# A change to a kernel

A Trainium2 kernel in Tile for eight cores. Each change is traced through the code before it is run; then its result is given, and at the end why.

## The inputs

From the reference program:

~~~python
D_MODEL = 1024
BATCH = 1
SEQ = 256
DEPTH = 4
MEM_LEN = 256
N_MIXERS = 3
MIX_W = 3 * D_MODEL // 4
XATTN_HEADS = 4
XATTN_W = D_MODEL - MIX_W
XATTN_HD = XATTN_W // XATTN_HEADS
DA_HD = 64
DA_HEADS = MIX_W // (2 * DA_HD)
Q_BLOCK = 128
N_BUCKETS = 32
MAX_DISTANCE = 128
HG_DK = 128
HG_HEADS = MIX_W // HG_DK
HG_DV = MIX_W // HG_HEADS
HG_CHUNK = 64
CONV_W = 3
D_FF = ((8 * D_MODEL // 3 + 255) // 256) * 256
LN_EPS = 1e-5
ALPHA = (2 * DEPTH) ** 0.25
BETA = (8 * DEPTH) ** -0.25
N_ATTN = (DEPTH + 2) // 3
N_HGRN = (DEPTH + 1) // 3
N_CONV = DEPTH // 3
ATTN_IN = 3 * MIX_W + XATTN_W
HGRN_IN = 5 * MIX_W + XATTN_W
CONV_IN = 3 * MIX_W + XATTN_W
kernel_name = 'hybrid_diffattn_hgrn2_shortconv_encoder'
_drawn_inputs = setup_float32
def setup_float32(seed: int = 0) -> dict:
    key = jax.random.key(0)
    ks = jax.random.split(key, 18)
    def nrm(k, shape, scale):
        return jax.random.normal(k, shape, jnp.float32) * scale
    return {
        'x': nrm(ks[0], (BATCH, SEQ, D_MODEL), 1.0),
        'mem': nrm(ks[1], (BATCH, MEM_LEN, D_MODEL), 1.0),
        'rel_bias': nrm(ks[2], (N_BUCKETS, DA_HEADS), 0.5),
        'attn_w_in': nrm(ks[3], (N_ATTN, D_MODEL, ATTN_IN), D_MODEL ** -0.5),
        'attn_lambda': nrm(ks[4], (N_ATTN, 4, DA_HD), 0.1),
        'attn_subln': 1.0 + nrm(ks[5], (N_ATTN, 2 * DA_HD), 0.02),
        'hgrn_w_in': nrm(ks[6], (N_HGRN, D_MODEL, HGRN_IN), D_MODEL ** -0.5),
        'hgrn_lower_bound': 1.0 + nrm(ks[7], (DEPTH, 2, MIX_W), 0.1),
        'hgrn_norm': 1.0 + nrm(ks[8], (N_HGRN, MIX_W), 0.02),
        'conv_w_in': nrm(ks[9], (N_CONV, D_MODEL, CONV_IN), D_MODEL ** -0.5),
        'conv_w': nrm(ks[10], (N_CONV, CONV_W, MIX_W), CONV_W ** -0.5),
        'mem_w_kv': nrm(ks[11], (DEPTH, D_MODEL, 2 * XATTN_W), D_MODEL ** -0.5),
        'w_o': nrm(ks[12], (DEPTH, D_MODEL, D_MODEL), BETA * D_MODEL ** -0.5),
        'ln_gain': 1.0 + nrm(ks[13], (DEPTH, 2, D_MODEL), 0.02),
        'ln_bias': nrm(ks[14], (DEPTH, 2, D_MODEL), 0.02),
        'ffn_w_up': nrm(ks[15], (DEPTH, D_MODEL, 2 * D_FF), D_MODEL ** -0.5),
        'ffn_conv': nrm(ks[16], (DEPTH, CONV_W, 2 * D_FF), CONV_W ** -0.5),
        'ffn_w_down': nrm(ks[17], (DEPTH, D_FF, D_MODEL), BETA * D_FF ** -0.5),
    }
def setup_float32(seed=0):
    import zlib
    import numpy as np
    out = dict(_drawn_inputs(seed))
    spreads = {}
    factors = {'attn_subln': 8.0, 'hgrn_lower_bound': 8.0, 'hgrn_norm': 25.421}
    for name, (base, spread) in spreads.items():
        noise = np.random.default_rng([zlib.crc32(name.encode()), seed]).standard_normal(out[name].shape)
        drawn = base * np.exp(spread * noise) if base else spread * noise
        out[name] = __import__('jax').numpy.asarray(drawn.astype(out[name].dtype))
    for name, factor in factors.items():
        out[name] = (out[name] * factor).astype(out[name].dtype)
    return out
def setup_inputs():
    return {k: jnp.asarray(v).astype(jnp.bfloat16) for k, v in setup_float32(0).items()}
~~~

## The kernel

This version passes the check below. Parts that the changes do not touch are left out, as marked.

~~~python
import math
import numpy as np
import ml_dtypes
import concourse.bass as bass
from concourse import mybir
BF = mybir.dt.bfloat16
F32 = mybir.dt.float32
A = mybir.AluOpType
AF = mybir.ActivationFunctionType
X = mybir.AxisListType.X
ALL = ("core_a", "core_b", "hbm")
GROUPS = [list(range(8))]
ALPHA = 8.0 ** 0.25
EPS = 1e-5
KINDS = [0, 1, 2, 0]
# ... lines 16 to 23 left out
def _onehot_rel():
    rel = np.arange(511) - 255
    n = np.abs(rel)
    nf = np.maximum(n, 1).astype(np.float32)
    large = 8 + (np.log(nf / np.float32(8)) / np.float32(math.log(16.0)) * np.float32(8)).astype(np.int32)
    large = np.minimum(large, 15)
    b = np.where(rel > 0, 16, 0) + np.where(n < 8, n, large)
    oh = np.zeros((32, 512), np.float32)
    oh[b, np.arange(511)] = 1.0
    return oh
# ... lines 34 to 93 left out
def kernel(tc, ins, outs):
    nc = tc.nc
    ve, se, te, gp, sy = nc.vector, nc.scalar, nc.tensor, nc.gpsimd, nc.sync
    pid = sy.partition_id()
    hd = pid % 6
    out = outs[0]
    ins = {k: v[tuple(slice(None) for _ in v.shape)] for k, v in ins.items()}
    from contextlib import ExitStack
    ET = mybir.EngineType
    with ExitStack() as st:
        pool = st.enter_context(tc.sbuf_pool(name="sb", bufs=1))
        pp = st.enter_context(tc.psum_pool(name="ps", bufs=1))
        dp = st.enter_context(tc.tile_pool(name="dr", bufs=1, space=bass.MemoryType.DRAM))
        st.enter_context(tc.manual_schedule(engines={ET.PE, ET.DVE, ET.Activation}))
        cnt = [0]
        def T(shape, dt=BF, tag=None, bufs=None, name=None):
            cnt[0] += 1
            kw = {}
            if tag is not None:
                kw["tag"] = tag
                if bufs is not None:
                    kw["bufs"] = bufs
# ... lines 116 to 125 stand in the diff
            eng.dma_start(out=s[:], in_=t[:])
            return s
        def dep(ins_, after, cls):
            if after is not None:
                tc.add_manual_dep(ins_.ins, after.ins.name,
                                  mybir.DependencyInfo(cls, mybir.DependencyReason.DATA), reason="order")
            return ins_
        def load(out_, in_, after=None, eng=sy, **kw):
            return dep(eng.dma_start(out=out_, in_=in_, **kw), after, mybir.DependencyClass.Sync)
# ... lines 135 to 137 left out
        gp_hd = gp_pid % 6
        se.preload_act_table_set(LNEXP)
# ... lines 140 to 151 stand in the diff
        wup = [None] * 4
        wdn = [None] * 4
        def load_win(l, after=None):
            kind = KINDS[l]
            src = ins[("attn_w_in", "hgrn_w_in", "conv_w_in")[kind]][l // 3]
# ... lines 157 to 166 stand in the diff
        def load_win_all(l, after=None):
            blk, xblk, nb = load_win(l, after)
            for j in range(nb):
                blk(j)
            xblk()
        def load_wo(l, after=None):
            wo[l] = T([128, 6, 128], tag="wo", bufs=2)
            load(wo[l][:], ins["w_o"][l, 0:768, :].rearrange("(r p) c -> p r c", p=128), after)
            wox[l] = T([128, 2, 128], tag="wox", bufs=2)
            load(wox[l][:], ins["w_o"][l, 768:1024, :].rearrange("(p a) c -> p a c", a=2), after)
        def load_up(l, after=None):
            wup[l] = T([128, 8, 704], tag="wup", bufs=2)
            for j in range(2):
                load(wup[l][:, :, j * 352:(j + 1) * 352],
                     ins["ffn_w_up"][l, :, bass.ds(pid * 352 + j * 2816, 352)].rearrange("(k p) c -> p k c", p=128), after)
        def load_dn(l, after=None):
            wdn[l] = T([128, 8, 3, 128], tag="wdn", bufs=1)
            src = ins["ffn_w_down"][l].rearrange("(r q) c -> q r c", r=8)
            load(wdn[l][:, :, 0:2, :], src[0:256].rearrange("(p i) r c -> p r i c", i=2), after)
            load(wdn[l][0:96, :, 2, :], src[256:352], after)
# ... lines 187 to 195 stand in the diff
        csel = T([128, 4, 96])
        se.dma_start(out=rows[0:8], in_=ins["ln_gain"].rearrange("l j c -> (l j) c")[:, bass.ds(sep * 128, 128)])
        se.dma_start(out=rows[8:16], in_=ins["ln_bias"].rearrange("l j c -> (l j) c")[:, bass.ds(sep * 128, 128)])
        se.dma_start(out=rows[16:24], in_=ins["hgrn_lower_bound"].rearrange("l j c -> (l j) c")[:, bass.ds(sep_hd * 128, 128)])
        se.dma_start(out=rows[24:25], in_=ins["hgrn_norm"][:, bass.ds(sep_hd * 128, 128)])
        se.dma_start(out=rows[25:27], in_=ins["attn_subln"])
# ... lines 202 to 219 stand in the diff
        ve.memset(onesel[:], 0.0)
        ve.memset(onesel[:, 1:2], 1.0 / 1024)
        oneb = T([128, 3])
        ve.tensor_copy(oneb[:], onesel[:])
# ... lines 224 to 235 left out
        msr = T([33, 256])
        gp.memset(msr[:], 0.0)
        up = T([128, 6, 258], name="upad")
# ... lines 239 to 285 stand in the diff
            ve.tensor_tensor(var[:], p[:, 256:512], msq[:], A.subtract)
# ... lines 287 to 299 stand in the diff
                te.matmul(p[:, b:b + 1], lhsT=rstd[0:1, b * 128:(b + 1) * 128], rhs=one11[:], start=True, stop=True)
# ... lines 301 to 310 stand in the diff
                return r, None
            rg = T([128, 256], F32, tag="resg", bufs=2)
            ve.tensor_scalar(rg[:], r[:], prm[:, idx + 1:idx + 2], None, A.mult)
            return r, rg
        def main_t(dst, w, c0, c1, z, first, last):
            for k in range(8):
                m = te.matmul(dst, lhsT=w[:, k, c0:c1], rhs=z[:, k], start=(first and k == 0), stop=(last and k == 7))
                if k == 0:
                    m0 = m
            return m0
        def corr_t(dst, c0, c1, corr, last=True):
# ... lines 322 to 325 left out
        def corr_r(dst, c0, c1, corr, b, last=True):
            te.matmul(dst, lhsT=msr[:, b * 128:(b + 1) * 128], rhs=corr[:, c0:c1], start=False, stop=last)
        def scaled(dst, src, rstd, s=1.0):
# ... lines 329 to 334 left out
        class XA:
            def __init__(self, l):
                self.l = l
# ... lines 338 to 352 left out
            def dg(self):
                rs = T([128, 2], F32, tag="xrs", bufs=1)
                ve.reciprocal(rs[:], self.sm[:])
                self.d = T([128, 2, 128], tag="xdg", bufs=1)
                for b in range(2):
                    ve.tensor_scalar(self.d[:, b], ident, rs[:, b:b + 1], None, A.mult)
            def wt(self):
                self.wp = PS()
                for k in range(2):
                    for b in range(2):
                        te.matmul(self.wp[:, k * 256 + b * 128:k * 256 + (b + 1) * 128], lhsT=self.pr[:, b, k * 128:(k + 1) * 128],
                                  rhs=self.d[:, b], start=True, stop=True)
            def cp(self):
                self.w = T([128, 2, 256], tag="xwt", bufs=1)
                ve.tensor_copy(self.w[:, 0], self.wp[:, 0:256])
                se.copy(self.w[:, 1], self.wp[:, 256:512])
            def o(self):
# ... lines 370 to 379 stand in the diff
            return sq
        def rms_mm(sq):
            p = PS()
            te.matmul(p[:, 0:256], lhsT=ones_e[:], rhs=sq[:], start=True, stop=True)
            return p
        def rms_fin(p, e):
            ln = T([128, 256], F32, tag="oln", bufs=1)
            se.activation(ln[:], p[:, 0:256], AF.Ln, bias=eps1[:, e:e + 1])
# ... lines 388 to 401 stand in the diff
            for b in range(2):
                main_r(vp[:, b * 128:(b + 1) * 128], w, 256, 384, z, b, b == 0 or not has, not has)
# ... lines 404 to 410 stand in the diff
                    corr_r(vp[:, b * 128:(b + 1) * 128], 256, 384, corr, b, b == 1)
                corr_t(xp[0:64, 0:256], 384, 448, corr)
                rc = rstd_cols(rstd)
# ... lines 414 to 421 left out
            xa = XA(l)
# ... lines 423 to 437 left out
            for m in range(2):
# ... lines 439 to 442 left out
                for b in range(2):
                    se.activation(pr[:, b], ss[m][:, b * 256:(b + 1) * 256], AF.Exp, bias=nm[:, b:b + 1], accum_out=sms[:, m, b:b + 1])
                prs.append(pr)
# ... lines 446 to 453 stand in the diff
                ve.reciprocal(rs[:, m], sms[:, m])
# ... lines 455 to 463 left out
                                  rhs=dgs[:, m, b], start=(m == 0), stop=(m == 1))
# ... lines 465 to 476 stand in the diff
            rp = rms_mm(sq)
            if early_x:
                xa.o()
# ... lines 480 to 492 stand in the diff
            ps2 = PS()
            main_t(ps2[:, 0:256], w, 128, 256, z, True, False)
            sp = stats_pick(tot)
# ... lines 496 to 502 stand in the diff
            corr_t(gbp[:, 0:256], 0, 128, corr)
# ... lines 504 to 509 stand in the diff
            xa.ex()
# ... lines 511 to 520 left out
            ve.tensor_scalar(t[:], cpad[:, 0:256], prm[:, 27:28], None, A.mult)
            ve.scalar_tensor_tensor(t[:], cpad[:, 1:257], prm[:, 28:29], t[:], A.mult, A.add)
# ... lines 523 to 532 stand in the diff
                for k in range(8):
                    m = te.matmul(fz[b][:, 0:256], lhsT=z[:, k, b * 128:(b + 1) * 128], rhs=w[:, k, 384:640], start=(k == 0), stop=False)
                    if b == 0 and k == 0:
                        m0 = m
            sp = stats_pick(tot)
            qg = PS()
            main_t(qg[:, 0:256], w, 0, 128, z, True, False)
# ... lines 540 to 546 stand in the diff
            corr_t(qg[:, 0:256], 0, 128, corr, False)
            corr_t(qg[:, 256:512], 256, 384, corr)
            corr_t(ixp[0:64, 256:512], 640, 704, corr)
# ... lines 550 to 561 left out
            xa = XA(l)
            qr = T([128, 2, 256], F32, tag="hq", bufs=1)
            ve.tensor_tensor(qr[:], qg[:].rearrange("p (a t) -> p a t", a=2), rstd[:, None, :].to_broadcast([128, 2, 256]), A.mult)
            qc = T([128, 2, 256], F32, tag="hqc", bufs=1)
# ... lines 566 to 571 left out
            for b in range(2):
# ... lines 573 to 581 stand in the diff
                ve.tensor_tensor(kk[:, b], lb1, u[:, b], A.subtract)
            pt = PT()
# ... lines 584 to 586 left out
            E = T([128, 2, 2, 7, 128], tag="hE", bufs=1)
            eps_ = []
            def emm(d, b):
# ... lines 590 to 593 left out
                te.matmul(p[:, 128:512], lhsT=lft, rhs=gmat[:, g0 + 256:g0 + 640], start=True, stop=True)
                p2 = PS()
                te.matmul(p2[:, 0:384], lhsT=lft, rhs=gmat[:, g0 + 640:g0 + 1024], start=True, stop=True)
# ... lines 597 to 604 stand in the diff
            ve.tensor_tensor(qs[:], qr[:, 0], qc[:, 0], A.mult)
# ... lines 606 to 612 stand in the diff
                for b, src in ((0, lo), (1, hi)):
                    ve.tensor_copy(QK[:, d, b, 0], src[:, b * 128:(b + 1) * 128])
                for lvl, h in ((1, 64), (2, 32), (3, 16), (4, 8)):
                    for half, src in ((0, lo), (1, hi)):
                        ve.tensor_copy(QK[:, d, :, lvl].rearrange("p b (n u h) -> p b u n h", u=2, h=h)[:, :, half],
                                       src.rearrange("p (b n u h) -> p b u n h", b=2, u=2, h=h)[:, :, half])
# ... lines 619 to 650 stand in the diff
                            hi = slice(n * 2 * h + h, (n + 1) * 2 * h)
                            s_, t_ = (lo, hi) if d == 0 else (hi, lo)
# ... lines 653 to 664 stand in the diff
            ds_ = T([128, 2, 32], F32, tag="hds", bufs=1)
# ... lines 666 to 690 stand in the diff
            for b in range(2):
                pt = PT()
                for k in range(8):
                    s = src[:, b, k::8] if major else src[:, b, k * 128:(k + 1) * 128]
                    te.transpose(pt[:, k * 128:(k + 1) * 128], s, ident)
                (ve.tensor_copy if b == 0 else se.copy)(dst[:, :, b * 128:(b + 1) * 128],
# ... lines 697 to 703 stand in the diff
        gp.dma_start(out=bvd[:], in_=bv[:])
        biasT = T([128, 2, 256])
        base = bvd[:]
        for b in range(2):
            src = bass.AP(base.tensor, base.offset + 128 - 128 * b, [[1, 128], [1, 256]])
            gp.dma_start(out=biasT[:, b, :], in_=src)
# ... lines 710 to 724 stand in the diff
            h = (l % 2) * 64
            kv = kvall[:, l // 2]
            p = PS()
# ... lines 728 to 735 left out
        prm = T([128, 32], F32)
# ... lines 737 to 741 left out
        res0 = T([128, 256], F32, tag="res", bufs=2)
        resg0 = T([128, 256], F32, tag="resg", bufs=2)
# ... lines 744 to 775 left out
        def params_hgrn():
# ... lines 777 to 791 left out
            for j in range(4):
                dg = T([128, 128], F32, tag="lbd", bufs=2)
# ... lines 794 to 796 left out
        def mk_diag(l):
            dg = T([128, 3, 2, 3, 128], tag="diag", bufs=1)
            for i in range(3):
                pc = 96 if i == 2 else 128
                for j in range(2):
                    for t in range(3):
                        c = j * 12 + l * 3 + t
                        ve.tensor_scalar(dg[0:pc, i, j, t], ident[0:pc], cvT[0:pc, i, c:c + 1], None, A.mult)
# ... lines 805 to 811 stand in the diff
            oall = T([128, 8, 256], tag="oall", bufs=2)
# ... lines 813 to 858 stand in the diff
            def sls(i):
                return [slice(j * 352 + i, j * 352 + 256, 2) if i < 2 else slice(j * 352 + 256, j * 352 + 352) for j in range(2)]
            def up_main(i):
                pc = 96 if i == 2 else 128
# ... lines 863 to 871 left out
            def up_corr(i):
                pc = 96 if i == 2 else 128
                for j in range(2):
                    d = pus[i][0:pc, j * 256:(j + 1) * 256]
                    te.matmul(d, lhsT=corr_u[:, sls(i)[j]], rhs=msr[:], start=False, stop=(j == 1))
                for j in range(2):
                    d = pus[i][0:pc, j * 256:(j + 1) * 256]
                    ve.tensor_tensor(up[0:pc, i * 2 + j, 1:257], d, rstd[0:pc], A.mult)
            def up_conv(i):
                pc = 96 if i == 2 else 128
                pv = PS()
                for j in range(2):
                    for t in range(3):
                        te.matmul(pv[0:pc, j * 256:(j + 1) * 256], lhsT=dg[0:pc, i, j, t, 0:pc], rhs=up[0:pc, i * 2 + j, t:t + 256],
                                  start=(t == 0), stop=(t == 2))
# ... lines 887 to 943 stand in the diff
~~~

## The check

Each version is built for the chip and then run in the instruction-level simulator with its race detector on. The run must end, and the outputs must be finite and agree with the reference within bounds. A version can fail by a data race, a semaphore race, a deadlock, NaN or inf, wrong values, a read of memory that it has not written, or a refusal by the build. The simulator fills memory that was never written with NaN and refuses most reads of bytes that still belong to an earlier tile. Tile gives a tile its slot at its first write; tiles of one tag take their slots in the order in which the code first writes them, while other ready work may be reordered; a deadlock over slots is found when the kernel is built.

## Change 1, to the kernel above

~~~diff
--- before.py
+++ after.py
@@ -116,10 +116,14 @@
             return pool.tile(shape, dt, name=name or f"t{cnt[0]}", **kw)
         def PS(shape=(128, 512)):
             cnt[0] += 1
-            return pp.tile(list(shape), F32, name=f"p{cnt[0]}", tag="b", bufs=6)
+            return pp.tile(list(shape), F32, name=f"p{cnt[0]}", tag="b", bufs=7)
         def PT():
             cnt[0] += 1
-            return pp.tile([128, 1024], BF, name=f"q{cnt[0]}", tag="bt", bufs=2)
+            return pp.tile([128, 1024], BF, name=f"q{cnt[0]}", tag="b", bufs=7)
+        junk = pp.tile([128, 512], F32, name="junk")
+        def keep_warm(ns):
+            for _ in range(int(ns / 187 + 0.5)):
+                te.matmul(junk[:, 0:448], lhsT=cpk[:, 0:128], rhs=cpk[:], start=True, stop=True)
         def const(arr, name, dt=BF, eng=gp):
             t = nc.inline_tensor(arr.astype(LB) if dt == BF else arr.astype(np.float32), name=name)
             s = T(list(arr.shape), dt, name="c_" + name)
@@ -140,12 +144,12 @@
         xmin = T([128, 2, 2, 1024], tag="big", bufs=2)
         xin, memin = xmin[:, 0], xmin[:, 1]
         eye = np.eye(128, dtype=np.float32)
+        cpk = const(np.concatenate([eye, eye[::-1], _diag_masks()], 1), "cpk", eng=sy)
         load(xin, ins["x"][0].rearrange("(b p) c -> p b c", p=128))
-        cpk = const(np.concatenate([eye, eye[::-1], _diag_masks()], 1), "cpk", eng=se)
         ident, anti, dmask = cpk[:, 0:128], cpk[:, 128:256], cpk[:, 256:448]
         relcol = T([32, 1])
         gp.dma_start(out=relcol[:], in_=ins["rel_bias"][:, bass.ds(gp_hd, 1)], allow_slow_non_contiguous=True)
-        oneh = const(_onehot_rel(), "onehot", eng=se)
+        oneh = const(_onehot_rel(), "onehot", eng=sy)
         win = [None] * 4
         wo = [None] * 4
         wox = [None] * 4
@@ -157,10 +161,10 @@
             nb = 5 if kind == 1 else 3
             w = T([128, 8, nb * 128 + 64], tag="win", bufs=2)
             win[l] = w
-            def blk(j):
+            def blk(j, after=after):
                 load(w[:, :, j * 128:(j + 1) * 128],
                      src[:, bass.ds(hd * 128 + j * 768, 128)].rearrange("(k p) c -> p k c", p=128), after)
-            def xblk():
+            def xblk(after=after):
                 load(w[:, :, nb * 128:],
                      src[:, bass.ds((pid // 2) * 64 + nb * 768, 64)].rearrange("(k p) c -> p k c", p=128), after)
             return blk, xblk, nb
@@ -187,9 +191,9 @@
         load(memin, ins["mem"][0].rearrange("(b p) c -> p b c", p=128))
         wkv = T([128, 4, 8, 64], tag="oall", bufs=2)
         load(wkv[:], ins["mem_w_kv"].rearrange("l (p k) c -> p l k c", k=8))
-        blk, xblk, _ = load_win(0)
-        blk(0)
-        blk(1)
+        blk0 = load_win(0)
+        blk0[0](0)
+        blk0[0](1)
         rows = T([32, 128])
         ve.memset(rows[:], 0.0)
         coretab = nc.inline_tensor(_core_table().astype(LB), name="coretab")
@@ -202,18 +206,20 @@
         se.dma_start(out=rows[27:30], in_=ins["conv_w"][0][:, bass.ds(sep_hd * 128, 128)])
         lamrow = T([128, 2, 4, 64])
         se.dma_start(out=lamrow[:], in_=ins["attn_lambda"].rearrange("n a d -> (n a d)").partition_broadcast(128))
-        blk(2)
-        xblk()
-        load(csel[:], coretab[bass.ds(pid, 1)].rearrange("a p c -> p (a c)"))
-        load_wo(0)
         lnrows = T([16, 1024])
-        load(lnrows[0:8], ins["ln_gain"].rearrange("l j c -> (l j) c"))
-        load(lnrows[8:16], ins["ln_bias"].rearrange("l j c -> (l j) c"))
         cvrows = T([24, 352])
-        for j in range(2):
-            load(cvrows[j * 12:(j + 1) * 12],
-                 ins["ffn_conv"].rearrange("l t c -> (l t) c")[:, bass.ds(pid * 352 + j * 2816, 352)])
-        load_up(0)
+        def loads_1(after):
+            blk0[0](2, after)
+            blk0[1](after)
+            load(csel[:], coretab[bass.ds(pid, 1)].rearrange("a p c -> p (a c)"), after)
+        def loads_2(after):
+            load_wo(0, after)
+            load(lnrows[0:8], ins["ln_gain"].rearrange("l j c -> (l j) c"), after)
+            load(lnrows[8:16], ins["ln_bias"].rearrange("l j c -> (l j) c"), after)
+            for j in range(2):
+                load(cvrows[j * 12:(j + 1) * 12],
+                     ins["ffn_conv"].rearrange("l t c -> (l t) c")[:, bass.ds(pid * 352 + j * 2816, 352)], after)
+            load_up(0, after)
         gball = T([128, 7, 8, 33])
         gp.memset(gball[:], 0.0)
         onesel = T([128, 3], F32)
@@ -239,47 +245,70 @@
         gp.memset(up[:, :, 0:258:257], 0.0)
         cpad = T([128, 258], F32, tag="lamx")
         gp.memset(cpad[:], 0.0)
-        def allgather(dst, src, pattern="R p f -> S p R f", **kw):
-            with tc.collective(replica_groups=GROUPS, shared_outs=[dst], sems=1) as cc:
-                (recv,) = cc.sems
-                inc = cc.remote_dma_broadcast_einops(dst, src, remote_sem=recv, repeat=pattern, **kw)
-                cc.wait_inc(recv, inc, acquire=[dst])
-        def prep_weights(w, C, l, j):
+        class Gather:
+            def __init__(self, *dsts):
+                self.dsts = dsts
+                self.n = 0
+            def __enter__(self):
+                self.cm = tc.collective(replica_groups=GROUPS, shared_outs=list(self.dsts), sems=len(self.dsts))
+                self.cc = self.cm.__enter__()
+                self.incs = []
+                return self
+            def send(self, src, pattern="R p f -> S p R f", **kw):
+                i = len(self.incs)
+                self.incs.append(self.cc.remote_dma_broadcast_einops(self.dsts[i], src, remote_sem=self.cc.sems[i], repeat=pattern, **kw))
+            def __exit__(self, *a):
+                if a[0] is None:
+                    for i, inc in enumerate(self.incs):
+                        self.cc.wait_inc(self.cc.sems[i], inc, acquire=[self.dsts[i]])
+                return self.cm.__exit__(*a)
+        def prep_weights(w, C, l, j, between=None):
             corr = T([33, C], tag=f"corr{C}", bufs=2)
             g = gball[:, 2 * l + j]
-            for c0 in range(0, C, 512):
-                c1 = min(C, c0 + 512)
+            for c0, c1 in ((0, C),) if C <= 512 else ((512, C), (0, 512)):
+                if c0 == 0 and between is not None:
+                    between()
                 p = PS()
                 for k in range(8):
                     te.matmul(p[0:33, 0:c1 - c0], lhsT=g[:, k, :], rhs=w[:, k, c0:c1], start=(k == 0), stop=(k == 7))
                 se.copy(corr[:, c0:c1], p[0:33, 0:c1 - c0])
             return corr
-        def send_z(p, res, resg, idx):
+        def send_z(p, res, resg, idx, fill=None):
+            zown = T([128, 256], F32, tag="zown", bufs=2)
+            zs = T([128, 2, 256], tag="zs", bufs=2)
+            part = T([2, 256], F32, tag="part", bufs=2)
+            tot = T([16, 256], F32, tag="tot", bufs=2)
             z = None
             if resg is not None:
-                zb = T([128, 256], tag="zb", bufs=2)
-                ve.scalar_tensor_tensor(zb[:], p, prm[:, idx:idx + 1], resg[:], A.mult, A.add)
                 z = T([128, 8, 256], tag="z", bufs=2)
-                allgather(z[:], zb[:])
-            zown = T([128, 256], F32, tag="zown", bufs=2)
-            ve.tensor_tensor(zown[:], p, res[:], A.add)
-            zs = T([128, 2, 256], tag="zs", bufs=2)
-            se.activation(zs[:, 1], zown[:], AF.Square)
-            ve.tensor_copy(zs[:, 0], zown[:])
-            q = PS()
-            te.matmul(q[0:2, 0:256], lhsT=oneb[:, 1:3], rhs=zs[:, 0], start=True, stop=False)
-            te.matmul(q[0:2, 0:256], lhsT=oneb[:, 0:2], rhs=zs[:, 1], start=False, stop=True)
-            part = T([2, 256], F32, tag="part", bufs=2)
-            se.copy(part[:], q[0:2, 0:256])
-            tot = T([16, 256], F32, tag="tot", bufs=2)
-            allgather(tot[:], part[:], "R p f -> S (R p) f")
-            return z, zown, tot
+            with Gather(*([z[:]] if z is not None else []), tot[:]) as ga:
+                if z is not None:
+                    zb = T([128, 256], tag="zb", bufs=2)
+                    ve.scalar_tensor_tensor(zb[:], p, prm[:, idx:idx + 1], resg[:], A.mult, A.add)
+                    ga.send(zb[:])
+                ve.tensor_tensor(zown[:], p, res[:], A.add)
+                se.activation(zs[:, 1], zown[:], AF.Square)
+                ve.tensor_copy(zs[:, 0], zown[:])
+                def partials():
+                    q = PS()
+                    te.matmul(q[0:2, 0:256], lhsT=oneb[:, 1:3], rhs=zs[:, 0], start=True, stop=False)
+                    te.matmul(q[0:2, 0:256], lhsT=oneb[:, 0:2], rhs=zs[:, 1], start=False, stop=True)
+                    se.copy(part[:], q[0:2, 0:256])
+                    ga.send(part[:], "R p f -> S (R p) f")
+                r = None
+                if fill is None:
+                    keep_warm(1000)
+                    partials()
+                    keep_warm(1100)
+                else:
+                    r = fill(partials)
+            return z, zown, tot, r
         def stats_pick(tot):
             p = PS()
             for j in range(2):
                 te.matmul(p[:, j * 256:(j + 1) * 256], lhsT=pick[:, j], rhs=tot[:], start=True, stop=True)
             return p
-        def stats_rest(p):
+        def stats_rest(p, zown, msr_too=True):
             msq = T([128, 256], F32, tag="msq", bufs=1)
             se.activation(msq[:], p[:, 0:256], AF.Square)
             var = T([128, 256], F32, tag="var", bufs=1)
@@ -287,13 +316,14 @@
             ve.tensor_scalar(var[:], var[:], 0.0, None, A.max)
             lnv = T([128, 256], F32, tag="lnv", bufs=1)
             se.activation(lnv[:], var[:], AF.Ln, bias=eps1[:, 0:1])
-            ve.tensor_copy(msr[0:1], p[0:1, 0:256])
-            se.activation(msr[32:33], lnv[32:33], AF.Exp, scale=0.5)
+            if msr_too:
+                ve.tensor_copy(msr[0:1], p[0:1, 0:256])
+                se.activation(msr[32:33], lnv[32:33], AF.Exp, scale=0.5)
             rstd = T([128, 256], F32, tag="rstd", bufs=2)
             se.activation(rstd[:], lnv[:], AF.Exp, scale=-0.5)
-            mean = T([128, 256], F32, tag="mean", bufs=2)
-            se.copy(mean[:], p[:, 0:256])
-            return mean, rstd
+            zc = T([128, 256], F32, tag="mean", bufs=2)
+            ve.tensor_tensor(zc[:], zown[:], p[:, 0:256], A.subtract)
+            return zc, rstd
         def rstd_cols(rstd):
             p = PS()
             for b in range(2):
@@ -301,10 +331,9 @@
             rc = T([128, 2], F32, tag="rc", bufs=2)
             se.copy(rc[:], p[:, 0:2])
             return rc
-        def residual(zown, mean, rstd, idx):
+        def residual(zc, rstd, idx):
             t = T([128, 256], F32, tag="rt", bufs=2)
-            ve.tensor_tensor(t[:], zown[:], mean[:], A.subtract)
-            ve.tensor_tensor(t[:], t[:], rstd[:], A.mult)
+            ve.tensor_tensor(t[:], zc[:], rstd[:], A.mult)
             r = T([128, 256], F32, tag="res", bufs=2)
             ve.tensor_scalar(r[:], t[:], ag_own[:, idx:idx + 1], ag_own[:, 8 + idx:9 + idx], A.mult, A.add)
             if idx == 6:
@@ -370,10 +399,10 @@
                 self.op = PS()
                 for m in range(2):
                     te.matmul(self.op[0:32, 0:256], lhsT=vx[:, self.l, m, :], rhs=self.w[:, m], start=(m == 0), stop=(m == 1))
-            def fin(self, dst):
+            def fin(self, ga):
                 xo = T([32, 256], tag="xo", bufs=2)
                 se.copy(xo[:], self.op[0:32, 0:256])
-                allgather(dst, xo[:], "R (p a) f -> S (R p) a f", sizes={"a": 2, "p": 16})
+                ga.send(xo[:], "R (p a) f -> S (R p) a f", sizes={"a": 2, "p": 16})
         def rms_sq(oT):
             sq = T([128, 256], tag="osq", bufs=1)
             se.activation(sq[:], oT, AF.Square)
@@ -388,14 +417,14 @@
             r = T([128, 256], F32, tag="orstd", bufs=1)
             se.activation(r[:], ln[:], AF.Exp, scale=-0.5)
             return r
-        def da_phase(l, z, tot, corr, xall, oall, mid=None, early_x=True):
+        def da_phase(l, z, tot, zown, corr, xall, oall, early_x=True):
             n = l // 3
             w = win[l]
             has = tot is not None
             qk = PS()
             m0 = main_t(qk[:, 0:256], w, 0, 128, z, True, not has)
             main_t(qk[:, 256:512], w, 128, 256, z, not has, not has)
-            mean = rstd = rc = None
+            zc = rstd = rc = None
             if has:
                 sp = stats_pick(tot)
             vp = PS()
@@ -404,7 +433,8 @@
             xp = PS()
             main_t(xp[0:64, 0:256], w, 384, 448, z, True, not has)
             if has:
-                mean, rstd = stats_rest(sp)
+                zc, rstd = stats_rest(sp, zown)
+                keep_warm(700)
                 corr_t(qk[:, 256:512], 128, 256, corr, False)
                 corr_t(qk[:, 0:256], 0, 128, corr)
                 for b in range(2):
@@ -446,8 +476,7 @@
             if early_x:
                 xa.mx()
                 xa.ex()
-            if mid is not None:
-                mid()
+            keep_warm(2400)
             rs = T([128, 2, 2], F32, tag="rs", bufs=2)
             dgs = T([128, 2, 2, 128], tag="dgs", bufs=1)
             for m in range(2):
@@ -465,12 +494,14 @@
             wt = T([128, 2, 256], tag="wT", bufs=1)
             ve.tensor_copy(wt[:, 0], wp[:, 0:256])
             se.copy(wt[:, 1], wp[:, 256:512])
+            keep_warm(400)
+            o = PS()
+            for k in range(2):
+                te.matmul(o[:, 0:256], lhsT=v[:, k], rhs=wt[:, k], start=(k == 0), stop=(k == 1))
             if early_x:
                 xa.dg()
                 xa.wt()
-            o = PS()
-            for k in range(2):
-                te.matmul(o[:, 0:256], lhsT=v[:, k], rhs=wt[:, k], start=(k == 0), stop=(k == 1))
+            keep_warm(200)
             sq = rms_sq(o[:, 0:256])
             if early_x:
                 xa.cp()
@@ -480,13 +511,16 @@
             r = rms_fin(rp, 0)
             om = T([128, 256], tag="om", bufs=2)
             ve.scalar_tensor_tensor(om[:], o[:, 0:256], sub_s[:, n:n + 1], r[:], A.mult, A.mult)
-            if early_x:
-                xa.fin(xall)
-            allgather(oall, om[:])
             if not early_x:
-                return m0, mean, rstd, xa
-            return m0, mean, rstd, None
-        def conv_phase(l, z, tot, corr, xall, oall):
+                with Gather(oall) as ga:
+                    ga.send(om[:])
+                return m0, zc, rstd, xa
+            with Gather(xall, oall) as ga:
+                xa.fin(ga)
+                ga.send(om[:])
+            keep_warm(1500)
+            return m0, zc, rstd, None
+        def conv_phase(l, z, tot, zown, corr, xall, oall):
             w = win[l]
             xp = PS()
             m0 = main_t(xp[0:64, 0:256], w, 384, 448, z, True, False)
@@ -496,7 +530,8 @@
             main_t(ps2[:, 256:512], w, 256, 384, z, False, False)
             gbp = PS()
             main_t(gbp[:, 0:256], w, 0, 128, z, True, False)
-            mean, rstd = stats_rest(sp)
+            zc, rstd = stats_rest(sp, zown)
+            keep_warm(700)
             corr_t(xp[0:64, 0:256], 384, 448, corr)
             corr_t(ps2[:, 0:256], 128, 256, corr, False)
             corr_t(ps2[:, 256:512], 256, 384, corr)
@@ -504,6 +539,7 @@
             xa = XA(l)
             xa.q(xp, rstd)
             xa.s()
+            keep_warm(2000)
             gc = T([128, 256], F32, tag="cgc", bufs=1)
             ve.tensor_tensor(gc[:], ps2[:, 0:256], rstd[:], A.mult)
             xa.mx()
@@ -523,10 +559,11 @@
             ve.scalar_tensor_tensor(t[:], cpad[:, 2:258], prm[:, 29:30], t[:], A.mult, A.add)
             om = T([128, 256], tag="om", bufs=2)
             ve.tensor_tensor(om[:], t[:], gbt[:], A.mult)
-            xa.fin(xall)
-            allgather(oall, om[:])
-            return m0, mean, rstd
-        def hgrn_phase(l, z, tot, corr, xall, oall):
+            with Gather(oall, xall) as ga:
+                ga.send(om[:])
+                xa.fin(ga)
+            return m0, zc, rstd
+        def hgrn_phase(l, z, tot, zown, corr, xall, oall):
             w = win[l]
             fz = [PS(), PS()]
             for b in range(2):
@@ -540,7 +577,7 @@
             main_t(qg[:, 256:512], w, 256, 384, z, False, False)
             ixp = PS()
             main_t(ixp[0:64, 256:512], w, 640, 704, z, True, False)
-            mean, rstd = stats_rest(sp)
+            zc, rstd = stats_rest(sp, zown)
             for b in range(2):
                 corr_r(fz[b][:, 0:256], 384, 640, corr, b)
             rc = rstd_cols(rstd)
@@ -573,9 +610,10 @@
                 ve.scalar_tensor_tensor(u[:, b], sg[:, b], 4.6e-5, lb1, A.max, A.mult)
                 ve.tensor_tensor(f[:, b], u[:, b], lb0, A.add)
             se.activation(qc[:], qc[:], AF.Exp, scale=-1.0)
+            lf = T([128, 2, 256], tag="hlf", bufs=1)
+            for b in range(2):
+                se.activation(lf[:, b], f[:, b], AF.Ln)
             se.activation(qc[:], qc[:], AF.Ln, bias=eps1[:, 2:3])
-            lf = T([128, 2, 256], tag="hlf", bufs=1)
-            se.activation(lf[:], f[:], AF.Ln)
             se.activation(qc[:], qc[:], AF.Exp, scale=-1.0)
             vd = T([128, 2, 128], tag="v", bufs=1)
             for b in range(2):
@@ -597,8 +635,10 @@
                 ef = E[:, d, b].rearrange("p l t -> p (l t)")
                 se.activation(ef[:, 0:512], p[:], AF.Exp)
                 se.activation(ef[:, 512:896], p2[:, 0:384], AF.Exp)
-            emm(0, 0)
-            emm(0, 1)
+            keep_warm(1500)
+            for d in range(2):
+                for b in range(2):
+                    emm(d, b)
             xa.q(ixp[:, 256:512], rstd)
             xa.s()
             qs = T([128, 256], tag="hqs", bufs=1)
@@ -606,7 +646,7 @@
             kT = T([128, 2, 256], tag="hkT", bufs=1)
             ve.tensor_copy(kT[:].rearrange("p d t -> p (d t)"), pt[:, 0:512])
             gs = T([128, 256], F32, tag="hgs", bufs=1)
-            ve.tensor_tensor(gs[:], qr[:, 1], qc[:, 1], A.mult)
+            ve.scalar_tensor_tensor(gs[:], qr[:, 1], prm[:, 24:25], qc[:, 1], A.mult, A.mult)
             QK = T([128, 2, 2, 7, 128], tag="big", bufs=2)
             def qkfill(d):
                 hi, lo = (qs[:], kT[:, d]) if d == 0 else (kT[:, d], qs[:])
@@ -619,32 +659,29 @@
                 for lvl, src in ((5, qs[:]), (6, kT[:, d])):
                     ve.tensor_copy(QK[:, d, :, lvl], src.rearrange("p (b t) -> p b t", b=2))
             qkfill(0)
+            qkfill(1)
             M = E
-            for b in range(2):
-                ve.tensor_tensor(M[:, 0, b].rearrange("p l t -> p (l t)"), E[:, 0, b].rearrange("p l t -> p (l t)"),
-                                 QK[:, 0, b].rearrange("p l t -> p (l t)"), A.mult)
-            emm(1, 0)
-            emm(1, 1)
+            for d in range(2):
+                for b in range(2):
+                    ve.tensor_tensor(M[:, d, b].rearrange("p l t -> p (l t)"), E[:, d, b].rearrange("p l t -> p (l t)"),
+                                     QK[:, d, b].rearrange("p l t -> p (l t)"), A.mult)
             xa.mx()
             for b in range(2):
                 se.mul(vd[:, b], ip[:, b * 128:(b + 1) * 128], rc[:, b:b + 1])
             xa.ex()
-            qkfill(1)
-            for b in range(2):
-                ve.tensor_tensor(M[:, 1, b].rearrange("p l t -> p (l t)"), E[:, 1, b].rearrange("p l t -> p (l t)"),
-                                 QK[:, 1, b].rearrange("p l t -> p (l t)"), A.mult)
-            xa.dg()
+            keep_warm(1500)
             at = PS()
             atv = at[:].rearrange("p (s t) -> p s t", s=2)
             te.matmul(at[:], lhsT=zeros[:], rhs=gmat[:, 0:512], start=True, stop=True)
             dgp = PS()
             dgv = dgp[:, 0:384].rearrange("p (b l t) -> p b l t", b=2, l=6)
             for d in range(2):
-                if d == 0:
-                    te.matmul(atv[:, 0, 128:256], lhsT=M[:, 0, 0, 0], rhs=M[:, 0, 1, 0], start=True, stop=True)
-                else:
-                    te.matmul(atv[:, 1, 0:128], lhsT=M[:, 1, 1, 0], rhs=M[:, 1, 0, 0], start=True, stop=True)
-                for b in range(2):
+                for b in range(2):
+                    for i, (la, lb_) in enumerate(((3, 3), (4, 4), (6, 5))):
+                        for j in range(4):
+                            sl = slice(j * 32, (j + 1) * 32)
+                            te.matmul(dgv[sl, b, d * 3 + i], lhsT=M[:, d, b, la, sl], rhs=M[:, d, b, lb_, sl],
+                                      start=True, stop=True, tile_position=(0, j * 32))
                     for lvl, h in ((1, 64), (2, 32)):
                         for n in range(64 // h):
                             lo = slice(n * 2 * h, n * 2 * h + h)
@@ -653,12 +690,10 @@
                             te.matmul(atv[s_, b, b * 128 + t_.start:b * 128 + t_.stop], lhsT=M[:, d, b, lvl, s_],
                                       rhs=M[:, d, b, lvl, t_], start=True, stop=True,
                                       tile_position=(0, s_.start))
-                    for i, (la, lb_) in enumerate(((3, 3), (4, 4), (6, 5))):
-                        for j in range(4):
-                            sl = slice(j * 32, (j + 1) * 32)
-                            te.matmul(dgv[sl, b, d * 3 + i], lhsT=M[:, d, b, la, sl], rhs=M[:, d, b, lb_, sl],
-                                      start=True, stop=True, tile_position=(0, j * 32))
-            xa.wt()
+                if d == 0:
+                    te.matmul(atv[:, 0, 128:256], lhsT=M[:, 0, 0, 0], rhs=M[:, 0, 1, 0], start=True, stop=True)
+                else:
+                    te.matmul(atv[:, 1, 0:128], lhsT=M[:, 1, 1, 0], rhs=M[:, 1, 0, 0], start=True, stop=True)
             dm = T([128, 2, 6, 32], F32, tag="hdm", bufs=1)
             for b in range(2):
                 ve.tensor_tensor(dm[:, b], dgv[:, b], dmask.rearrange("p (l t) -> p l t", l=6), A.mult)
@@ -666,25 +701,29 @@
             ve.reduce_sum(ds_[:], dm[:].rearrange("p b l t -> p b t l"), axis=X)
             aT = T([128, 2, 256], tag="wT", bufs=1)
             se.copy(aT[:].rearrange("p s t -> p (s t)"), at[:])
+            aT4 = aT[:].rearrange("p s (u t) -> p (s u) t", u=2)
             for j in range(4):
                 sl = slice(j * 32, (j + 1) * 32)
-                for b in range(2):
-                    (ve.tensor_copy if b == 0 else se.copy)(aT[sl, b, b * 128 + j * 32:b * 128 + (j + 1) * 32], ds_[sl, b])
-            xa.cp()
+                (ve.tensor_copy if j % 2 == 0 else se.copy)(aT4[sl, 0::3, j * 32:(j + 1) * 32], ds_[sl])
+            keep_warm(800)
+            xa.dg()
+            xa.wt()
             o = PS()
             for b in range(2):
                 te.matmul(o[:, 0:256], lhsT=vd[:, b], rhs=aT[:, b], start=(b == 0), stop=(b == 1))
             sq = rms_sq(o[:, 0:256])
+            t = T([128, 256], F32, tag="ho", bufs=1)
+            ve.tensor_tensor(t[:], o[:, 0:256], gs[:], A.mult)
+            xa.cp()
+            rp = rms_mm(sq)
             xa.o()
-            rp = rms_mm(sq)
             r = rms_fin(rp, 1)
-            t = T([128, 256], F32, tag="ho", bufs=1)
-            ve.scalar_tensor_tensor(t[:], o[:, 0:256], prm[:, 24:25], r[:], A.mult, A.mult)
             om = T([128, 256], tag="om", bufs=2)
-            ve.tensor_tensor(om[:], t[:], gs[:], A.mult)
-            xa.fin(xall)
-            allgather(oall, om[:])
-            return m0, mean, rstd
+            ve.tensor_tensor(om[:], t[:], r[:], A.mult)
+            with Gather(xall, oall) as ga:
+                xa.fin(ga)
+                ga.send(om[:])
+            return m0, zc, rstd
         xT = T([128, 8, 256], tag="z", bufs=2)
         memT = T([128, 8, 256], tag="zsq", bufs=1)
         def transpose_in(dst, src, major):
@@ -697,7 +736,7 @@
                                                         pt[:].rearrange("p (k s) -> p k s", k=8))
         transpose_in(xT, xin, False)
         pb = PS()
-        te.matmul(pb[0:1, :], lhsT=relcol[:], rhs=oneh[:], start=True, stop=True)
+        loads_1(te.matmul(pb[0:1, :], lhsT=relcol[:], rhs=oneh[:], start=True, stop=True))
         bv = T([1, 512])
         ve.tensor_copy(bv[:], pb[0:1, :])
         bvd = dp.tile([1, 512], BF, name="bvd")
@@ -710,15 +749,17 @@
         transpose_in(memT, memin, True)
         kvT = T([128, 2, 256])
         kvall = T([128, 2, 8, 256], tag="big", bufs=2)
-        for a in range(2):
-            p = PS()
-            for l in (2 * a, 2 * a + 1):
-                h = (l % 2) * 64
-                for k in range(8):
-                    te.matmul(p[h:h + 64, 0:256], lhsT=wkv[:, l, k, :],
-                              rhs=memT[:, k], start=(k == 0), stop=(k == 7), tile_position=(0, h))
-            ve.tensor_copy(kvT[:, a], p[:, 0:256])
-            allgather(kvall[:, a], kvT[:, a])
+        with Gather(kvall[:, 0], kvall[:, 1]) as ga:
+            for a in range(2):
+                p = PS()
+                for l in (2 * a, 2 * a + 1):
+                    h = (l % 2) * 64
+                    for k in range(8):
+                        te.matmul(p[h:h + 64, 0:256], lhsT=wkv[:, l, k, :],
+                                  rhs=memT[:, k], start=(k == 0), stop=(k == 7), tile_position=(0, h))
+                kvc = ve.tensor_copy(kvT[:, a], p[:, 0:256])
+                ga.send(kvT[:, a])
+        loads_2(kvc)
         kx = T([64, 4, 256])
         vx = T([128, 4, 2, 32])
         def prep_kx(l):
@@ -805,7 +846,8 @@
             return dg
         gmat = T([128, 2048])
         gmat_d = nc.inline_tensor(_segment_matrices().astype(LB), name="gmat")
-        z, tot, corr, res, resg = xT, None, None, res0, resg0
+        params()
+        z, tot, corr, zown, res, resg = xT, None, None, None, res0, resg0
         for l in range(4):
             kind = KINDS[l]
             xall = T([128, 2, 256], tag="xall", bufs=2)
@@ -813,46 +855,54 @@
             if l > 0:
                 dg = mk_diag(l)
             if kind == 1:
-                m0, mean, rstd = hgrn_phase(l, z, tot, corr, xall[:], oall[:])
+                m0, zc, rstd = hgrn_phase(l, z, tot, zown, corr, xall[:], oall[:])
             elif kind == 2:
-                m0, mean, rstd = conv_phase(l, z, tot, corr, xall[:], oall[:])
+                m0, zc, rstd = conv_phase(l, z, tot, zown, corr, xall[:], oall[:])
             elif l == 0:
-                m0, _, _, xa = da_phase(l, z, None, None, xall[:], oall[:], mid=params, early_x=False)
+                m0, _, _, xa = da_phase(l, z, None, None, None, xall[:], oall[:], early_x=False)
                 prep_kx(0)
                 xa.s()
                 xa.mx()
                 xa.ex()
-                params_late()
+                keep_warm(1500)
                 xa.dg()
                 xa.wt()
                 xa.cp()
                 xa.o()
-                xa.fin(xall[:])
+                with Gather(xall[:]) as ga:
+                    xa.fin(ga)
+                params_late()
                 dg = mk_diag(0)
                 for j in range(1, 4):
                     prep_kx(j)
             else:
-                m0, mean, rstd, _ = da_phase(l, z, tot, corr, xall[:], oall[:])
+                m0, zc, rstd, _ = da_phase(l, z, tot, zown, corr, xall[:], oall[:])
             if l > 0:
-                res, resg = residual(zown, mean, rstd, 2 * (l - 1) + 1)
+                res, resg = residual(zc, rstd, 2 * (l - 1) + 1)
+                if l == 1:
+                    load(gmat[:], gmat_d[:], m0)
+                if l < 3:
+                    load_win_all(l + 1, m0)
+                if l == 1:
+                    load_wo(1, m0)
+                    load_up(1, m0)
                 load_dn(l, m0)
                 if l < 3:
-                    load_win_all(l + 1, m0)
                     corr = prep_weights(win[l + 1], 3 * 128 + 64, l, 1)
+                    keep_warm(600)
             p = PS()
+            parts = [(wox[l][:, a], xall[:, a]) for a in range(2)]
+            heads = [(wo[l][:, r], oall[:, r]) for r in range(6)]
+            seq = heads + parts if kind != 1 and l != 3 else parts + heads
+            for i, (lw, rw) in enumerate(seq):
+                te.matmul(p[:, 0:256], lhsT=lw, rhs=rw, start=(i == 0), stop=(i == 7))
+            def fill(partials):
+                def between():
+                    keep_warm(300)
+                    partials()
+                return prep_weights(wup[l], 704, l, 0, between)
+            z2, zown, tot, corr_u = send_z(p[:, 0:256], res, resg, 2 * l, fill)
             if l == 0:
-                for r in range(6):
-                    te.matmul(p[:, 0:256], lhsT=wo[l][:, r], rhs=oall[:, r], start=(r == 0), stop=False)
-                for a in range(2):
-                    te.matmul(p[:, 0:256], lhsT=wox[l][:, a], rhs=xall[:, a], start=False, stop=(a == 1))
-            else:
-                for a in range(2):
-                    te.matmul(p[:, 0:256], lhsT=wox[l][:, a], rhs=xall[:, a], start=(a == 0), stop=False)
-                for r in range(6):
-                    te.matmul(p[:, 0:256], lhsT=wo[l][:, r], rhs=oall[:, r], start=False, stop=(r == 5))
-            z2, zown, tot = send_z(p[:, 0:256], res, resg, 2 * l)
-            if l == 0:
-                corr_u = prep_weights(wup[0], 704, 0, 0)
                 params_hgrn()
             gall = T([128, 3, 8, 256], tag="big", bufs=2)
             pus = []
@@ -887,57 +937,62 @@
                 sa = T([128, 256], F32, tag="sa", bufs=2)
                 se.activation(sa[0:pc], pv[0:pc, 0:256], AF.Silu)
                 return sa, pv
-            def up_gate(i, sa, pv):
+            def up_gate(i, sa, pv, ga):
                 pc = 96 if i == 2 else 128
                 gt = T([128, 256], tag="gt", bufs=3)
                 ve.tensor_tensor(gt[0:pc], sa[0:pc], pv[0:pc, 256:512], A.mult)
-                allgather(gall[0:pc, i], gt[0:pc])
+                ga.send(gt[0:pc])
             u0 = up_main(0)
             if l == 0:
                 load_dn(0, u0)
                 load_win_all(1, u0)
-                load_wo(1, u0)
-                load(gmat[:], gmat_d[:], u0)
-                load_up(1, u0)
             elif l < 3:
                 load_up(l + 1, u0)
                 load_wo(l + 1, u0)
             sp = stats_pick(tot)
             up_main(1)
-            mean, rstd = stats_rest(sp)
+            zc, rstd = stats_rest(sp, zown)
             up_corr(0)
             up_corr(1)
             up_main(2)
-            s0 = up_conv(0)
-            up_corr(2)
-            up_gate(0, *s0)
-            s1 = up_conv(1)
-            up_gate(1, *s1)
-            s2 = up_conv(2)
-            up_gate(2, *s2)
+            with Gather(gall[:, 0], gall[:, 1], gall[0:96, 2]) as ga:
+                s0 = up_conv(0)
+                up_corr(2)
+                up_gate(0, *s0, ga)
+                s1 = up_conv(1)
+                up_gate(1, *s1, ga)
+                s2 = up_conv(2)
+                up_gate(2, *s2, ga)
             se.preload_act_table_set(LNEXP)
-            res, resg = residual(zown, mean, rstd, 2 * l)
+            res, resg = residual(zc, rstd, 2 * l)
+            keep_warm(1500)
             p = PS()
             for i in range(3):
                 pc = 96 if i == 2 else 128
                 for r in range(8):
                     te.matmul(p[:, 0:256], lhsT=wdn[l][0:pc, r, i], rhs=gall[0:pc, i, r], start=(i == 0 and r == 0), stop=(i == 2 and r == 7))
-                if l == 0 and i == 1:
-                    corr = prep_weights(win[1], 704, 0, 1)
-            z, zown, tot = send_z(p[:, 0:256], res, resg, 2 * l + 1)
-            if l < 3:
-                corr_u = prep_weights(wup[l + 1], 704, l + 1, 0)
-        mean, rstd = stats_rest(stats_pick(tot))
+            def fill2(partials):
+                keep_warm(1000)
+                partials()
+                if l == 0:
+                    return prep_weights(win[1], 704, 0, 1)
+                keep_warm(1300)
+            z, zown, tot, c = send_z(p[:, 0:256], res, resg, 2 * l + 1, fill2)
+            if l == 0:
+                corr = c
+        zc, rstd = stats_rest(stats_pick(tot), zown, False)
         t = T([128, 256], F32, tag="rt", bufs=2)
-        ve.tensor_tensor(t[:], zown[:], mean[:], A.subtract)
-        ve.tensor_tensor(t[:], t[:], rstd[:], A.mult)
         y = T([128, 256], tag="om", bufs=2)
-        ve.tensor_scalar(y[:], t[:], prm[:, 7:8], prm[:, 15:16], A.mult, A.add)
-        pt = PT()
         yr = T([128, 2, 128], tag="v", bufs=1)
         obs = T([128, 2, 8, 128], tag="zsq", bufs=1)
+        pt = PT()
+        with Gather(obs[:, 0], obs[:, 1]) as ga:
+            for b in range(2):
+                h = slice(b * 128, (b + 1) * 128)
+                ve.scalar_tensor_tensor(t[:, h], zc[:, h], prm[:, 7:8], rstd[:, h], A.mult, A.mult)
+                ve.tensor_scalar(y[:, h], t[:, h], prm[:, 15:16], None, A.add)
+                te.transpose(pt[:, h], y[:, h], ident)
+                se.copy(yr[:, b], pt[:, h])
+                ga.send(yr[:, b])
         for b in range(2):
-            te.transpose(pt[:, b * 128:(b + 1) * 128], y[:, b * 128:(b + 1) * 128], ident)
-            (ve.tensor_copy if b == 0 else se.copy)(yr[:, b], pt[:, b * 128:(b + 1) * 128])
-            allgather(obs[:, b], yr[:, b])
             sy.dma_start(out=out[0, b * 128:(b + 1) * 128, :], in_=obs[:, b].rearrange("p r c -> p (r c)"))
~~~

### Trace

1. Hunks in order.
- PSUM: `PS` goes from 6 to 7 buffers on tag "b"; `PT` moves from "bt" (2) to "b"; a `junk` tile and `keep_warm` matmuls are added.
- `cpk` and `oneh` load on the sync queue; `blk`/`xblk` take `after`.
- Start loads are regrouped into `loads_1(after)` and `loads_2(after)`: blk 2, xblk, `csel`; then wo, `lnrows`, `cvrows`, wup.
- `allgather` becomes class `Gather`, one semaphore per destination. `prep_weights` does columns 512..704 first and takes `between`. `send_z` takes `fill`.
- `stats_rest` takes `zown` and returns `zc`; `residual` uses it.
- `fin` sends into a `Gather`; the da, conv and hgrn phases change signatures and operation order. hgrn runs four `emm` calls in one run, moves the `prm[:, 24:25]` factor into `gs`, reorders the tiled matmuls and merges the diagonal copies.
- The kv gather is one `Gather` with two destinations; `params()` moves before the layer loop.
- Layer loop: loads of `gmat`, `wo[1]`, `wup[1]` and later weights move; output projection order, fills, up gate and final output change.

2. PSUM banks. Old total: 6 + 2 = 8 banks. New: 7 for "b" plus 1 for `junk` = 8. `PT` is [128,1024] bf16 = 2048 bytes, and `PS` is 512 fp32 = 2048 bytes, so one slot size serves both. This fits the eight 2 KiB banks the Trainium skill gives.

3. `keep_warm`: `te.matmul(junk[:, 0:448], lhsT=cpk[:, 0:128], rhs=cpk[:], ...)`. `cpk` is 128 + 128 + 192 = 448 wide, since `dmask = cpk[:, 128+128:448]`. The output is 448 columns, under 512. `cpk` is loaded before the first call. No printed line reads `junk`, and its writers are all on TensorE. Closed.

4. Does each `Gather` send to the right destination? `send` uses `i = len(self.incs)`. In da: `Gather(xall, oall)`, then `xa.fin(ga)` and `ga.send(om[:])`. In conv: `Gather(oall, xall)`, then om and `fin`. hgrn matches da. In `send_z`: z if present, then tot. With `resg` None (idx 7), only `tot` is listed and only partials send. The up gather lists three destinations, and `up_gate` runs 0, 1, 2; index 2 has 96 partitions on both sides. The orders agree.

5. `prep_weights`. For C = 448, the loop is `((0, 448),)`. For C = 704 it is (512,704), then (0,512), with `between` called before the second. Thus `partials` runs exactly once in `fill`. `gball[:, 2l+j]` has the same index as in the old calls: `wup[l]` with (l,0), `win[1]` with (0,1). Closed.

6. Start loads. `loads_1(te.matmul(pb...))` waits for the pb matmul, which needs `relcol` and `oneh`, neither in that group. `loads_2(kvc)` waits for the second kv copy, which needs `memT` and `wkv`, loaded before. There is no cycle there. The uses of `csel`, `lnrows` and `cvrows` lie in lines left out; `prm` and the parameter functions stand after `loads_2` in the text.

7. Weight loads, layer by layer. Layer 0: `load_dn(0, u0)` and `load_win_all(1, u0)` remain. Layer 1, after the phase call: `load_wo(1, m0)` and `load_up(1, m0)`, then `load_dn(1, m0)` and `load_win_all(2, m0)`. `wo[1]` is first read in `heads = [(wo[l][:, r], ...)]`, below the load. `wup[1]` is first read in `fill` inside `send_z`, also below. `win[1]` was loaded in layer 0. Layers 1 and 2 load up and wo for l+1 after `u0`. These orders hold.

8. The same question for `gmat`: who writes it before its first read? Old code: in layer 0, `load(gmat[:], gmat_d[:], u0)`. The diff deletes that line. The new writer is
`if l == 1: load(gmat[:], gmat_d[:], m0)`
which stands after the `if kind == 1: m0, zc, rstd = hgrn_phase(...)` chain and after `residual`. `KINDS = [0, 1, 2, 0]`, so l = 1 is the hgrn layer.

9. First trips. Layer 0 runs `da_phase`; no printed line of that path reads `gmat`, and the `l == 1` test is false, so nothing is written. Layer 1 calls `hgrn_phase`. Inside, `emm(d, b)` for (0,0) issues `te.matmul(p[:, 128:512], lhsT=lft, rhs=gmat[:, g0 + 256:g0 + 640], ...)` and the p2 matmul with `gmat[:, g0 + 640:g0 + 1024]`. Later `te.matmul(at[:], lhsT=zeros[:], rhs=gmat[:, 0:512], ...)` reads it again. All of these are traced before the load is.

10. Could the load still run first? Its `after` is `m0`, the first fz matmul of the same phase, so in time it might start early. But the dependencies follow the order in which accesses are traced: reads first, then the write, so the load is a write that must wait for those reads (WAR). Nothing makes a read wait for a later write. `gmat = T([128, 2048])` only names the tile, and its slot comes at the first write, which is this load. The first `emm` therefore reads a tile with neither bytes nor a slot.

11. Is there another writer? The printed text holds only `gmat = T([128, 2048])`, `gmat_d = nc.inline_tensor(...)` and the one load. `gmat_d` is the DRAM constant, not the tile. The left-out parts of `hgrn_phase` and `emm` are unchanged, and the earlier version loaded `gmat` in layer 0. No line closes the suspicion.

12. Remaining places. Four `emm` calls in a row take two banks each, and the two Exp activations free them in order; `ixp`, `ip` and `pt` stay live beside them, within seven. Merged copy: `aT4[sl, 0::3, ...]` picks (s,u) = (0,0) and (1,1), the diagonal blocks b = 0, 1, matching `ds_[sl]` of shape [32, 2, 32]. Moving gain `prm[:, 24:25]` into `gs` leaves the product unchanged. The final output `zc * prm[:,7] * rstd + prm[:,15]` equals the old formula. No fault here.

13. Weighing: the arithmetic rewrites, gather pairing and bank count hold up. The moved `gmat` load is certain on every schedule: layer 1's `emm` matmuls read the tile before any write to it in program order. The forecast is a read of memory never written, met at the first `emm` in layer 1, possibly already while the kernel is built, since the tile has no slot then. A report as NaN or as a build stop is the lesser alternative.

Verdict before the run: it reads memory that it has not written, or goes out of bounds (chance of passing: 3 in 100).

### Result

The version read memory that it had not written, or went out of bounds.

~~~text
concourse.bass_interp.WorkerFailure: Worker process crashed during simulation: 1 (exit code 1), 2 (exit code 1), 3 (exit code 1), 4 (exit code 1), 5 (exit code 1), 6 (exit code 1), 7 (exit code 1), 8 (exit code 1)
Worker 1 raised RuntimeError: Attempt to read data for sbuf tensor t50_285 (id: 48) accessed memory that's uninitialized
(The other workers' errors are in this exception's `raised`, and on stderr.)
~~~

## Trying a fix

Steps 8 to 10 found it: the message's uninitialized read, on the SBUF tensor t50_285, is most likely gmat's, though left-out T calls prevent an exact count to 50. The load must precede hgrn_phase in program order; layer 0's u0 group supplies that.

~~~diff
--- before.py
+++ after.py
@@ -880,6 +880,4 @@
             if l > 0:
                 res, resg = residual(zc, rstd, 2 * (l - 1) + 1)
-                if l == 1:
-                    load(gmat[:], gmat_d[:], m0)
                 if l < 3:
                     load_win_all(l + 1, m0)
@@ -947,4 +945,5 @@
                 load_dn(0, u0)
                 load_win_all(1, u0)
+                load(gmat[:], gmat_d[:], u0)
             elif l < 3:
                 load_up(l + 1, u0)
~~~

The load now stands in layer 0, so every gmat read in layer 1 comes after it in program order and waits for its bytes. The tile has a slot of its own, so no tile is displaced and no space is added. The build already ended before, which speaks against a slot deadlock. What remains is a fault in later phases that the early stop hid, such as a race in the regrouped gathers, or another tile being t50. Chance of passing: 80 in 100.

The patched version passed the check.

The pass confirms that the late load of `gmat` was the fault, and that nothing hidden behind the early stop fails this check; the patched version was not run on a chip. The patch cures the fault. It gives up only the load's move to layer 1. That t50_285 is `gmat` was inferred past left-out `T` calls, and the run bears it out, since only that load moved.

## Why change 1 failed

Dependencies follow the order in which the code traces accesses, a rule of the framework: a load traced after a read waits for that read and never feeds it. Before the change, the layer-0 load behind `u0` came ahead of `hgrn_phase`.

On a chip (not run) the matmuls would take whatever bytes lie in that SBUF range, and the values that `emm` puts into `E` in layer 1 would be wrong without an error.

The trace in hindsight. The forecast was right for the right cause; steps 8 to 10 decided it. The recounted numbers stand: 7 + 1 = 8 banks, 448 columns for `cpk`, 2048 bytes per slot, two banks per `emm`.

One detail of step 7 is false: in layer 1 the code issues `load_win_all(2, m0)` first, then `load_wo(1, m0)` and `load_up(1, m0)`, and `load_dn(1, m0)` last. Each weight is still loaded ahead of its first read, so the conclusion of that step stands.

The missing slot of steps 10 and 13 did not stop the build. The run settles the doubt in step 13 between a build stop, NaN and a refused read: the simulator refused the read. The patched version keeps every other moved load and the seven-slot tag, so the closings in steps 2, 4, 6, 7 and 12 hold as far as the check reaches. Step 11 rested partly on left-out lines of `hgrn_phase`; step 12 did so for the slot count.

To carry over. When a change moves the load of a constant tile in a layer loop, find the first call that reads the tile, also inside phase functions, and check that the load is traced before that call. An `after` on an early instruction does not put a load ahead of reads already traced.
